# A change to a kernel

A Trainium2 kernel in raw Bass. Each change is traced through the code before it is run; then its result is given, and at the end why.

## The inputs

From the reference program:

~~~python
D_MODEL = 1024
BATCH = 1
SEQ = 256
DEPTH = 2
MEM_TOKENS = 256
GRID_W = 64
A_HEADS = 4
A_HEAD_DIM = D_MODEL // 8
A_WIDTH = A_HEADS * A_HEAD_DIM
A_CONV = 5
A_CHUNK = 128
B_HEADS = 8
B_HEAD_DIM = D_MODEL // 16
B_WIDTH = B_HEADS * B_HEAD_DIM
NA_ROWS = 8
NA_COLS = 16
C_HEADS = 8
C_HEAD_DIM = D_MODEL // 16
C_WIDTH = C_HEADS * 2 * C_HEAD_DIM
Q_BLOCK = 128
X_HEADS = 4
X_HEAD_DIM = D_MODEL // X_HEADS
FFN_HIDDEN = -(-8 * D_MODEL // (3 * 256)) * 256
ROPE_THETA = 10000.0
LN_EPS = 1e-5
DEEPNORM_ALPHA = (2 * DEPTH) ** 0.25
DEEPNORM_BETA = (8 * DEPTH) ** -0.25
N_EVEN = (DEPTH + 1) // 2
N_ODD = DEPTH // 2
EVEN_IN = 4 * A_WIDTH + 4 * A_HEADS + 3 * B_WIDTH
STATE_NEG = -1e30
MEM_LEN = 256
BLOCK_Q = 128
H_A = 8
DH_A = 64
DC_A = 128
H_IDX = 8
DH_IDX = 64
TOPK_MAX = 256
H_SB = 8
DH_SB = 64
C_CONV = 512
CONV_W = 3
W_A = H_A * DH_A
W_SB = H_SB * DH_SB
W_BRANCH = 512
N_BRANCH = 3
H_X = 4
DH_X = 128
D_FF = 2816
N_BUCKETS = 32
MAX_DISTANCE = 128
N_LN = 4
def setup_inputs(seed=0):
    out = dict(first_inputs(seed))
    for name, value in second_inputs(seed + 1).items():
        if name != "x":
            out[name + "_2"] = value
    return out
def setup_inputs(seed=0):
    import zlib
    import numpy as np
    out = dict(_drawn_inputs(seed))
    spreads = {}
    factors = {'even_rpb': 8.0,
     'odd_lambda': 6.864,
     'odd_subln_g': 7.336,
     'b_gate_2': 8.0,
     'kv_norm_g_2': 8.0,
     'rel_bias_2': 8.0}
    for name, (base, spread) in spreads.items():
        noise = np.random.default_rng([zlib.crc32(name.encode()), seed]).standard_normal(out[name].shape)
        drawn = base * np.exp(spread * noise) if base else spread * noise
        out[name] = __import__('jax').numpy.asarray(drawn.astype(out[name].dtype))
    for name, factor in factors.items():
        out[name] = (out[name] * factor).astype(out[name].dtype)
    return out
~~~

## The kernel

This version passes the check below. Parts that the changes do not touch are left out, as marked.

~~~python
from contextlib import ExitStack
import numpy as np
import concourse.bass as bass
from concourse import mybir
F32 = mybir.dt.float32
F32R = mybir.dt.float32r
ALU = mybir.AluOpType
ACT = mybir.ActivationFunctionType
AX = mybir.AxisListType.X
P = 128
D = 1024
KC = D // P
S = 256
TB = S // P
TILE = 2048
RAW, PARTS = 3, 3
# ... lines 17 to 19 left out
EPS = 1e-5
# ... lines 21 to 27 left out
CONST = {}
# ... lines 29 to 34 left out
def shape_constants():
# ... lines 36 to 45 left out
    rot = np.zeros((P, P))
# ... lines 47 to 54 left out
    c["cos"] = np.tile(np.cos(ang), (4, 1))
    c["sin"] = np.tile(np.sin(ang), (4, 1))
# ... lines 57 to 70 left out
def program(nc, ctx, A, out, LAST=14):
    def sb(name, shape, dt=F32, on=None):
        return (on or ctx).enter_context(nc.sbuf_tensor(name, shape, dt))
    def sem(name):
        return ctx.enter_context(nc.semaphore(name))
    x = sb("x", [P, TB, D])
    z = sb("z", [P, TB, D])
    xh = sb("xh", [P, KC, S], F32R)
    xl = sb("xl", [P, KC, S], F32R)
# ... lines 80 to 85 left out
    oh = sb("oh", [P, KC, S], F32R)
    ol = sb("ol", [P, KC, S], F32R)
# ... lines 88 to 91 left out
    ident = sb("ident", [P, P])
    ones = sb("ones", [P, P])
    prob = sb("prob", [P, 2, 512])
    probT = sb("probT", [P, 2, 512])
    logit = sb("logit", [P, 2, 512])
# ... lines 97 to 144 left out
    oc = sb("oc", [P, 640], F32, st)
    rq = sb("rq", [P, 16, S], F32, st)
    rt = sb("rt", [P, 3, 512], F32, st)
    rs = sb("rs", [P, 2, 512], F32, st)
    dv = sb("dv", [P, TB, D], F32, st)
    lamt = sb("lamt", [P, 4, 64], F32, st)
    lam = sb("lam", [P, 8], F32, st)
    on = sb("on", [P, 8, TB, P], F32, st)
    osq = sb("osq", [P, 2, TB * P], F32, st)
    oss = sb("oss", [P, 3, 8 * TB], F32, st)
# ... lines 155 to 184 left out
    ps = [ctx.enter_context(nc.psum_tensor(f"bank{b}", [P, 512], F32)) for b in range(8)]
# ... lines 186 to 190 left out
    def sig(name):
        if name not in named:
            named[name] = sem(name)
        return named[name]
    weight_tiles = []
    where = {}
    uses = [0] * 8
    given = [0] * 8
    turn = {"acc": 0, "work": 0}
    halves = {}
    def result(name):
        b, n, _, _ = where[name]
        return ps[b], b, n
    SUB = []
    for layer in range(2):
        for kind in (("even", "odd")[layer], "cross", "ffn"):
            SUB.append((kind, 1, layer, 0))
    for layer in range(2):
        for kind, which in (("ffn", 0), ("merge", 0), ("cross", 0), ("ffn", 1)):
# ... lines 210 to 215 stand in the diff
        if block_no == 1:
            return A["ffn_w_gu"][layer], A["ffn_w_down"][layer]
        return A["ffn_w_in_2"][layer, which], A["ffn_w_out_2"][layer, which]
    def norm_of(j):
        kind, blk, layer, which = SUB[j]
        if blk == 1:
            return A["ln_g"][layer, j % 3], A["ln_b"][layer, j % 3], 1.0
        n = (j - 6) % 4
        return A["ln_g_2"][layer, n], A["ln_b_2"][layer, n], 0.5 if kind == "ffn" else 1.0
    def cross_of(blk, layer):
        if blk == 1:
            return A["mem"][0], A["mem_wq"][layer], A["mem_wkv"][layer], A["mem_wo"][layer], 2
        return A["mem_2"][0], A["xa_wq_2"][layer], A["xa_wkv_2"][layer], A["xa_wo_2"][layer], 1
    def cross_after(j):
        return j + 1 < LAST and SUB[j + 1][0] == "cross"
    half_names, copies, in_banks, mem_start = [], [], [], {}
    def await_halves(eng, n):
        eng.wait_ge(sig("part_high"), n)
        b, _, _, freed = where[half_names[n - 1]] if in_banks[n - 1] else (None,) * 4
# ... lines 235 to 240 left out
    def _(pe):
        owed = [0]
        counted = [0]
        def mm(o, a, b, start, stop, full=None, transpose=False):
            ins = pe.transpose(o, a, b) if transpose else pe.matmul(o, a, b, start=start, stop=stop)
            if full is not None:
                bank = where[full][0]
                where[full][2] = min(len(weight_tiles) - 1, counted[0])
                ins.then_inc(bank_full[bank], 1)
            elif owed[0]:
                ins.then_inc(sig("weights_used"), owed[0])
                counted[0] += owed[0]
                owed[0] = 0
        def take(name, ring="work", frees=1):
            b = turn[ring] % 4 + (4 if ring == "work" else 0)
            turn[ring] += 1
            if given[b]:
                pe.wait_ge(bank_free[b], given[b])
            given[b] += frees
            uses[b] += 1
            assert name not in where, name
            where[name] = [b, uses[b], 0, given[b]]
            return ps[b]
        def await_read(*names):
            for name in names:
                pe.wait_ge(bank_free[where[name][0]], where[name][3])
        def weights(pieces, nk):
            n = len(weight_tiles)
            w = sum(piece.shape[-1] for piece in pieces)
            weight_tiles.append((pieces, nk, w))
            pe.wait_ge(sig("w_high"), n + 1)
            pe.wait_ge(sig("w_low"), n + 1)
            s = n % PARTS
            return (wh[:, s, 0:nk * w].rearrange("p (k c) -> p k c", k=nk),
                    wl[:, s, 0:nk * w].rearrange("p (k c) -> p k c", k=nk))
        def three(o, ah, al, bh, bl, first, last, full=None):
            mm(o, ah, bl, first, False)
            mm(o, al, bh, False, False)
            mm(o, ah, bh, False, last, full)
        def parts(name, in_bank=True):
            halves[name] = len(halves)
            half_names.append(name)
            copies.append((copies[-1] if copies else 0) + (not in_bank))
            in_banks.append(in_bank)
        def await_parts(n=None):
            await_halves(pe, len(halves) if n is None else n)
        def proj_T(name, pieces, nk, sh, sl, k0=0, ring="work", frees=1, entry=False):
            h, l = weights(pieces, nk)
            o = take(name, ring, frees)
            for m in range(2):
                for k in range(nk):
                    if entry and m == 0 and k % 4 == 0:
                        await_parts(len(halves) - 1 + k // 4)
                    c = slice(m * P, m * P + P)
# ... lines 295 to 307 stand in the diff
                        tok = slice(t * P, t * P + P)
                        last = k0 + k == k_total - 1
                        three(o[t][:, 0:width], sh[:, k0 + k, tok], sl[:, k0 + k, tok], h[:, k, :], l[:, k, :],
                              k0 + k == 0, last, names[t] if last else None)
                owed[0] += 1
        def to_T(name, src, ring="work"):
            o = take(name, ring)
            for c in range(4):
                mm(o[:, c * P:c * P + P], src[:, c * P:c * P + P], ident[:, :], True, True,
                   name if c == 3 else None, transpose=True)
        def x_to_T(i, blocks=range(TB)):
            for t in blocks:
                if i == 0:
                    pe.wait_ge(sig("x_loaded"), 16)
                for half in range(2):
# ... lines 323 to 325 left out
                    parts(("xT", i, t, half))
        def mem_to_T(j):
            mem_no[0] += 1
            pe.wait_ge(sig("mem_loaded"), 16 * mem_no[0])
            for t in range(TB):
                for half in range(2):
                    to_T(("memT", j, t, half), mem_n[:, t, half * 512:half * 512 + 512])
                    parts(("memT", j, t, half))
        def y_tile(j, W, half, k0, kc):
            if k0 == 0:
                for t in range(TB):
                    take(("y", j, t, half), "acc")
            return weights([W[k0 * P:min(k0 + 4, kc) * P, half * 512:half * 512 + 512]], min(4, kc - k0))
        def y_products(j, t, half, k0, kc, sh, sl, tile):
            h, l = tile
            name = ("y", j, t, half)
            o = ps[where[name][0]]
            for k in range(k0, min(k0 + 4, kc)):
                tok = slice(t * P, t * P + P)
                three(o[:, :], sh[:, k, tok], sl[:, k, tok], h[:, k - k0, :], l[:, k - k0, :], k == 0, k == kc - 1,
                      name if k == kc - 1 else None)
        def y_step(j, W, half, k0, kc, sh, sl):
            tile = y_tile(j, W, half, k0, kc)
            for t in range(TB):
                y_products(j, t, half, k0, kc, sh, sl, tile)
            owed[0] += 1
        def out_proj(j, W, kc, sh, sl, need=None, steps=None):
            if steps is None:
                steps = [(half, k0) for half in range(2) for k0 in range(0, kc, 4)]
            held = 0 if cross_after(j) else 3 if kc > KC else 2
            for half, k0 in steps[:len(steps) - held]:
                if need:
                    need(min(k0 + 4, kc))
                y_step(j, W, half, k0, kc, sh, sl)
                if half == 0 and k0 + 4 >= kc and cross_after(j):
                    mem_start[j + 1] = len(halves)
                    mem_to_T(j + 1)
            tiles = []
            for half, k0 in steps[len(steps) - held:]:
                if need:
                    need(min(k0 + 4, kc))
                tiles.append(y_tile(j, W, half, k0, kc))
                y_products(j, 0, half, k0, kc, sh, sl, tiles[-1])
            for i, (half, k0) in enumerate(steps[len(steps) - held:]):
                if i == held - 1 and j + 1 < LAST:
                    x_to_T(j + 1, [0])
                y_products(j, 1, half, k0, kc, sh, sl, tiles[i])
                owed[0] += 1
            if cross_after(j):
                cross_kv(j + 1)
            elif j + 1 < LAST:
                x_to_T(j + 1, [1])
        def gate_tile(l_, k):
            n, i = divmod(k, 3)
            c0 = 4296 + 1024 * i + n * S
            proj_T(("bgate", l_, n, i), [A["w_mix_in_2"][l_][:, c0:c0 + S]], KC, xh, xl)
        def conv_tile(l_, i):
            what, c0 = (("cc", 3272), ("ch", 3784), ("cb", 2760))[i % 3]
# ... lines 384 to 387 left out
        def cross_kv(j):
            _, blk, layer, _ = SUB[j]
            _, _, wkv, _, c = cross_of(blk, layer)
            await_parts()
# ... lines 392 to 397 left out
        def transposed_probs(u, src):
            pe.wait_ge(sig("prob_ready"), unit[0] + u + 1)
            name = ("T", unit[0] + u)
            o = take(name)
            for kb in range(TB):
                for t in range(TB):
                    mm(o[:, kb * S + t * P:kb * S + t * P + P], src(t, kb), ident[:, :], True, True,
                       name if kb == 1 and t == 1 else None, transpose=True)
        def cross(j):
            _, blk, layer, _ = SUB[j]
            _, wq, _, wo, c = cross_of(blk, layer)
            await_parts()
# ... lines 410 to 414 left out
            steps = [(half, k0) for k0 in range(0, 4 * c, 4) for half in range(2)]
            for t in range(4 + 3):
# ... lines 417 to 428 left out
                if c == 2 and t == 5:
                    await_parts(base + 2)
                    y_step(j, wo, *steps[0], 4 * c, oh, ol)
                if t >= 3:
                    u = t - 3
                    await_read(("T", unit[0] + u))
# ... lines 435 to 444 left out
            await_parts()
            out_proj(j, wo, 4 * c, oh, ol, steps=steps[2:] if c == 2 else steps)
        def ffn(j):
# ... lines 448 to 454 left out
            out_proj(j, wdown, HC, hh, hl, need=lambda k: await_parts(base + (k + 1) // 2))
        def even(j):
            W = A["even_w_in"][0]
            await_parts()
# ... lines 459 to 533 left out
            for t in range(TB):
                for d in range(2):
                    await_read(("ST", d, t))
                    o = take(("num", d, t), "acc")
                    for hd in range(4):
                        mm(o[:, hd * P:hd * P + P], smT[:, d, t, hd, :], av[:, t, hd, 0:P], True, True,
                           ("num", d, t) if hd == 3 else None)
            await_read(("bq", 0), ("bq", 1), ("bk", 0), ("bk", 1), ("bv", 0), ("bv", 1))
            def score(u):
                r = slice(64 * (u % 2), 64 * (u % 2) + 64)
                o = take(("S", unit[0] + u))
                for tb in range(TB):
                    mm(o[:, tb * S:tb * S + S], bq[r, u // 2, tb * P:tb * P + P], bk[r, u // 2, :], True, True,
                       ("S", unit[0] + u) if tb == 1 else None)
            for t in range(TB):
                pe.wait_ge(sig("mlstm_out"), t + 1)
                to_T(("hT", t), logit[:, t, :])
                parts(("aT", t), in_bank=False)
            mlstm_parts = len(halves)
            for t in range(8 + 3):
                if 2 <= t < 10:
                    u = t - 2
                    transposed_probs(u, lambda tb, kb: prob[:, u % 2, tb * S + kb * P:tb * S + kb * P + P])
                if t < 8:
                    score(t)
                if t in (1, 3):
                    await_parts(mlstm_parts)
                    y_step(j, A["even_w_out"][0], t // 2, 0, KC, oh, ol)
                if t >= 3:
                    u = t - 3
                    await_read(("T", unit[0] + u))
                    heads_out(("O", unit[0] + u - u % 2), u, lambda kb: bv[:, kb, u * 64:u * 64 + 64],
                              lambda kb: probT[:, u % 2, kb * S:kb * S + S], "work")
            unit[0] += 8
            await_parts()
            out_proj(j, A["even_w_out"][0], KC, oh, ol, steps=[(0, 4), (1, 4)])
        def heads_out(name, u, v_of, p_of, ring="acc"):
            o = take(name, ring) if u % 2 == 0 else ps[where[name][0]]
            r = slice(64 * (u % 2), 64 * (u % 2) + 64)
            for kb in range(TB):
                mm(o[r, 0:S], v_of(kb), p_of(kb), kb == 0, kb == 1, name if u % 2 and kb == 1 else None)
            if u % 2:
# ... lines 576 to 625 stand in the diff
            await_parts()
            proj_N([("ckv", l_, t) for t in range(TB)], W, 512, P, KC, xh, xl)
            h, l = weights([W[:, 1152:1216], W[:, 1152:1216], W[:, 1216:1224]], KC)
            o = take(("ik", l_))
            for k in range(KC):
                three(o[:, 0:S], h[:, k, 0:P], l[:, k, 0:P], xh[:, k, :], xl[:, k, :], k == 0, k == KC - 1,
                      ("ik", l_) if k == KC - 1 else None)
            o = take(("iw", l_))
            for t in range(TB):
                for k in range(KC):
                    tok = slice(t * P, t * P + P)
                    three(o[:, t * 8:t * 8 + 8], xh[:, k, tok], xl[:, k, tok], h[:, k, P:P + 8], l[:, k, P:P + 8],
                          k == 0, k == KC - 1, ("iw", l_) if t == 1 and k == KC - 1 else None)
            owed[0] += 1
            for n in range(2):
                proj_T(("iq", l_, n), [W[:, 640 + n * S:640 + n * S + S]], KC, xh, xl)
            pe.wait_ge(sig("ckv_normed"), 2 * (l_ + 1))
            o = take(("ckT", l_))
            for t in range(TB):
                mm(o[:, t * P:t * P + P], ckn[:, t, :], ident[:, :], True, True, ("ckT", l_) if t == 1 else None,
                   transpose=True)
            await_read(("ik", l_), ("iq", l_, 0), ("iq", l_, 1))
            for u in range(8):
                r = slice(64 * (u % 2), 64 * (u % 2) + 64)
                o = take(("dot", l_, u))
                for tb in range(TB):
                    mm(o[:, tb * S:tb * S + S], iqT[r, u // 2, tb * P:tb * P + P], ikT[r, :], True, True,
                       ("dot", l_, u) if tb == 1 else None)
            for n in range(2):
                proj_T(("qa", l_, n), [W[:, n * S:n * S + S]], KC, xh, xl)
            for n in range(2):
                proj_T(("qs", l_, n), [W[:, 1224 + n * S:1224 + n * S + S]], KC, xh, xl)
            for n in range(2):
                proj_T(("ks", l_, n), [W[:, 1736 + n * S:1736 + n * S + S]], KC, xh, xl)
            proj_N([("vs", l_, t) for t in range(TB)], W, 2248, 512, KC, xh, xl)
# ... lines 661 to 689 left out
            for t in range(-1, 8 + 4):
# ... lines 691 to 704 left out
                if 3 <= t <= 10:
                    u = t - 3
                    await_read(("T", unit[0] + u))
# ... lines 708 to 723 left out
            await_parts()
# ... lines 725 to 730 left out
            await_parts()
            out_proj(j, A["w_mix_out_2"][l_], KC, oh, ol)
        unit = [0]
# ... lines 734 to 746 left out
    def raw_tile(n):
        _, nk, w = weight_tiles[n]
        return raw[:, n % RAW, 0:nk * w]
    @block.scalar
    def _(act):
# ... lines 752 to 754 left out
        unit = [0]
        def split_to(n):
            while tile[0] <= min(n, len(weight_tiles) - 1):
                t = tile[0]
                act.wait_ge(raw_full[t % RAW], raw_done[t])
                if t >= PARTS:
                    act.wait_ge(sig("weights_used"), t - PARTS + 1)
                _, nk, w = weight_tiles[t]
                act.activation(wh[:, t % PARTS, 0:nk * w], raw_tile(t), ACT.Copy).then_inc(sig("w_high"), 1)
                tile[0] += 1
        def ahead(name, look=PARTS - 1):
            split_to(where[name][2] + look)
        def get(name, look=PARTS - 1):
            b, n, _, _ = where[name]
            ahead(name, look)
            act.wait_ge(bank_full[b], n)
            return ps[b]
        def await_read(name):
            act.wait_ge(bank_free[where[name][0]], where[name][3])
        def free(name, ins):
            ins.then_inc(bank_free[where[name][0]], 1)
        def link(ins):
            step[0] += 1
            ins.then_inc(sig("act_step"), 1)
            act.wait_ge(sig("act_step"), step[0])
        def high(name, dst, src):
            assert halves[name] == high_no[0], name
            high_no[0] += 1
            act.activation(dst, src, ACT.Copy).then_inc(sig("part_high"), 1)
        def wait(name, n):
            act.wait_ge(sig(name), n)
        def quad(ap):
            return ap.rearrange("p (c s) -> p c s", c=4)
        def two(ap):
            return ap.rearrange("p (c s) -> p c s", c=2)
# ... lines 790 to 794 left out
        def norm(j):
            for t in range(TB):
                ahead(("y", j, 1 if cross_after(j) else t, 1))
                wait("var_ready", 2 * j + t + 1)
                act.activation(mv[:, t, 2:3], mv[:, t, 1:2], ACT.Sqrt).then_inc(sig("std_ready"), 1)
                if j + 1 < LAST and not cross_after(j):
                    x_to_T(j + 1, [t])
        def out_proj(j):
            if cross_after(j):
                for t in range(TB):
                    for half in range(2):
                        name = ("memT", j + 1, t, half)
                        high(name, mh[:, half * 4:half * 4 + 4, t * P:t * P + P], quad(get(name)[:, :]))
            norm(j)
            if cross_after(j):
                c = cross_of(SUB[j + 1][1], 0)[4]
                for n in range(2 * c):
                    name = ("xk", j + 1, n)
                    o = get(name)
                    free(name, act.activation(xk[:, 2 * n:2 * n + 2, :], two(o[:, :]), ACT.Copy))
                x_to_T(j + 1)
        def exps(g, src, dst, k0=0):
# ... lines 817 to 821 left out
        def probs_T(g):
            name = ("T", g)
            o = get(name)
            free(name, act.activation(probT[:, g % 2, :], o[:, :], ACT.Copy))
        def softmax(n_units, biased, after, beside=None):
# ... lines 827 to 847 left out
        def cross(j):
            c = cross_of(SUB[j][1], 0)[4]
            base = unit[0]
            def query(n):
                name = ("xq", j, n)
                o = get(name)
                free(name, act.activation(xq[:, 2 * n:2 * n + 2, :], two(o[:, :]), ACT.Copy,
                                          scale=float((c * P) ** -0.5)))
# ... lines 856 to 876 left out
        def even(j):
# ... lines 878 to 896 left out
            for n in range(2):
                o = get(("bk", n))
                free(("bk", n), act.activation(bk[:, 2 * n:2 * n + 2, :], two(o[:, :]), ACT.Copy))
            ahead("cum")
# ... lines 901 to 904 left out
            act.activation(mm_[:, 5, :, :, :], mm_[:, 5, :, :, :], ACT.Exp, scale=-1.0).then_inc(sig("mlstm_small"), 1)
# ... lines 906 to 912 left out
            for d in range(2):
                for half in range(2):
                    name = ("KV", d, half)
                    o = get(name)
                    free(name,
                           act.activation(cn[:, d, 2 * half:2 * half + 2, :],
                                          o[:, 0:260].rearrange("p (h e) -> p h e", h=2), ACT.Copy))
            for t in range(TB):
                for d in range(2):
                    name = ("ST", d, t)
                    o = get(name)
                    free(name, act.activation(smT[:, d, t, :, :], quad(o[:, :]), ACT.Copy))
            for t in range(TB):
                await_read(("hT", t))
                wait("distances_stored", 16)
                high(("aT", t), oh[:, 0:4, t * P:t * P + P], quad(probT[:, t, :]))
            base = unit[0]
            def after(u):
                if u % 2:
                    name = ("O", base + u - 1)
                    o = get(name)
                    high(name, oh[:, 4 + u // 2, :], o[:, 0:S])
# ... lines 935 to 960 stand in the diff
            out_proj(j)
        def gate_tile(l_, k):
            n, i = divmod(k, 3)
            name = ("bgate", l_, n, i)
            o = get(name)
            if k >= 10:
                await_read(("branch", l_, (k - 2) // 3, (k - 2) % 3))
            for m in range(2):
                r = ROWS["b_gate_2"] + (l_ * 3 + i) * 8 + 2 * n + m
                ins = act.activation(open_gate(k)[:, m * S:m * S + S], o[:, m * S:m * S + S], ACT.Sigmoid,
                                     bias=pc[:, r:r + 1])
            free(name, ins)
        def conv_tile(l_, i):
            n = i // 3
            if i % 3 == 0:
# ... lines 976 to 978 left out
                free(("cc", l_, n), act.activation(bm[:, 1, :], o[:, :], ACT.Copy))
            elif i % 3 == 2:
                get(("cb", l_, n))
                await_read(("cb", l_, n))
                high(("yc", l_, n), yh[:, 8 + 2 * n:10 + 2 * n, :], two(bm[:, 1, :]))
        def merge(j):
            l_ = SUB[j][2]
            ahead(("ckv", l_, 1))
            wait("ckv_var", l_ + 1)
            act.activation(cks[:, 2:4], cks[:, 0:2], ACT.Sqrt).then_inc(sig("ckv_std"), 1)
            o = get(("ik", l_))
            free(("ik", l_), act.activation(ikT[:, :], o[:, 0:S], ACT.Copy))
            for n in range(2):
                o = get(("iq", l_, n))
                free(("iq", l_, n),
                       act.activation(iqT[:, 2 * n:2 * n + 2, :], two(o[:, :]), ACT.Copy))
# ... lines 995 to 1011 left out
            for t in range(8 + 2):
# ... lines 1013 to 1020 left out
                if 1 <= t <= 8:
                    u = t - 1
                    await_read(("later", l_, u))
                    act.activation(probT[:, u % 2, :], logit[:, u % 2, :], ACT.Exp).then_inc(sig("stick_probs"), 1)
# ... lines 1025 to 1032 left out
            for t in range(-1, 8 + 4):
                if 2 <= t < 10:
                    probs_T(unit[0] + t - 2)
                if 0 <= t < 8:
# ... lines 1037 to 1039 left out
                    exps(g, logit[:, g % 2, :], prob[:, g % 2, :]).then_inc(sig("exp_done"), 1)
# ... lines 1041 to 1064 left out
    def _(dve):
# ... lines 1066 to 1068 left out
        unit = [0]
        biased_no = [0]
        def split_to(n):
            while tile[0] <= min(n, len(weight_tiles) - 1):
                t = tile[0]
                dve.wait_ge(raw_full[t % RAW], raw_done[t])
                dve.wait_ge(sig("w_high"), t + 1)
                if t >= PARTS:
                    dve.wait_ge(sig("weights_used"), t - PARTS + 1)
                _, nk, w = weight_tiles[t]
                dve.tensor_tensor(wl[:, t % PARTS, 0:nk * w], raw_tile(t),
                                  wh[:, t % PARTS, 0:nk * w].bitcast(F32), ALU.subtract)\
                   .then_inc(sig("w_low"), 1)
                tile[0] += 1
        def ahead(name, look=PARTS - 1):
            split_to(where[name][2] + look)
        def get(name, look=PARTS - 1):
            b, n, _, _ = where[name]
            ahead(name, look)
            dve.wait_ge(bank_full[b], n)
            return ps[b]
        def free(name, ins):
            ins.then_inc(bank_free[where[name][0]], 1)
        def await_read(name):
            dve.wait_ge(bank_free[where[name][0]], where[name][3])
        def wait(name, n):
            dve.wait_ge(sig(name), n)
        def link(ins):
            step[0] += 1
            ins.then_inc(sig("dve_step"), 1)
            dve.wait_ge(sig("dve_step"), step[0])
        def low(name, dst, src, hi, from_bank=True):
            assert halves[name] == low_no[0], name
            low_no[0] += 1
            wait("part_high", low_no[0])
            assert in_banks[low_no[0] - 1] == from_bank, name
            ins = dve.tensor_tensor(dst, src, hi.bitcast(F32), ALU.subtract)
            if from_bank:
                free(name, ins)
            else:
                ins.then_inc(sig("part_low"), 1)
        def copy_used(name):
            wait("part_low", copies[halves[name]])
        def quad(ap):
            return ap.rearrange("p (c s) -> p c s", c=4)
        def two(ap):
            return ap.rearrange("p (c s) -> p c s", c=2)
        def along(v, n):
            return v.unsqueeze(2).broadcast_to([P, v.shape[1], n])
# ... lines 1118 to 1124 left out
        def out_proj(j):
# ... lines 1126 to 1144 left out
            for t in range(TB):
# ... lines 1146 to 1155 left out
                for half in range(2):
# ... lines 1157 to 1162 left out
                    dve.scalar_tensor_tensor(x[:, t, f], z[:, t, f], mv[:, t, 3:4], gb[:, 1, f],
                                             ALU.mult, ALU.add).then_inc(sig("x_ready"), 1)
# ... lines 1165 to 1190 left out
                free(("S", g), dve.tensor_tensor(logit[:, g % 2, :], o[:, :], bm[:, g % 2, :], ALU.add))
# ... lines 1192 to 1229 left out
        def even(j):
# ... lines 1231 to 1314 left out
            for d in range(2):
                t2 = 1 - d
                for half in range(2):
# ... lines 1318 to 1320 left out
                    free(name, dve.tensor_tensor(cn[:, d, h2, :], o[:, 0:260].rearrange("p (h e) -> p h e", h=2),
                                                 along(mm_[:, 6, d, t2, h2], 130), ALU.mult))
                    await_read(name)
                link(dve.tensor_tensor(mm_[:, 8, d, t2, :], mm_[:, 8, d, t2, :], cn[:, d, :, P], ALU.add))
# ... lines 1325 to 1327 left out
            link(dve.reciprocal(mm_[:, 9, :, :, :], mm_[:, 9, :, :, :]))
            for t in range(TB):
                for d in range(2):
                    name = ("num", d, t)
                    o = get(name)
                    h_d = quad(prob[:, d, :])
                    rd = along(mm_[:, 9, d, t, :], P)
# ... lines 1335 to 1337 left out
                    else:
                        free(name, dve.tensor_tensor(h_d, quad(o[:, :]), cn[:, d, :, 0:P], ALU.add))
                        await_read(name)
                        link(dve.tensor_tensor(h_d, h_d, rd, ALU.mult))
                dve.tensor_tensor(logit[:, t, :], prob[:, 0, :], prob[:, 1, :], ALU.add)\
                   .then_inc(sig("mlstm_out"), 1)
                wait("mlstm_out", t + 1)
            dve.wait_ge(bank_free[where[("ao", 1)][0]], where[("ao", 1)][3])
            for t in range(TB):
                name = ("hT", t)
                o = get(name)
                free(name, dve.tensor_tensor(quad(probT[:, t, :]), quad(o[:, :]), ao[:, :, t * P:t * P + P], ALU.mult))
            for t in range(TB):
                low(("aT", t), ol[:, 0:4, t * P:t * P + P], quad(probT[:, t, :]), oh[:, 0:4, t * P:t * P + P], False)
            base = unit[0]
            def after(u):
                if u % 2:
                    name = ("O", base + u - 1)
                    o = get(name)
                    low(name, ol[:, 4 + u // 2, :], o[:, 0:S], oh[:, 4 + u // 2, :])
# ... lines 1358 to 1365 stand in the diff
            dve.tensor_reduce(lam[:, 0:2], rt[:, 0, 0:128].rearrange("p (a e) -> p a e", a=2), AX, ALU.add)\
               .then_inc(sig("lam_sums"), 1)
            wait("lam_exp", 1)
            link(dve.tensor_tensor(lam[:, 4:5], lam[:, 3:4], lam[:, 2:3], ALU.subtract))
            link(dve.tensor_scalar(lam[:, 5:6], lam[:, 4:5], -LAM_INIT, None, ALU.add))
            link(dve.tensor_scalar(lam[:, 6:7], pc[:, ROWS["odd_subln_g"]:ROWS["odd_subln_g"] + 1],
# ... lines 1372 to 1397 stand in the diff
                        o = get(("S", g, c))
                        ins = dve.tensor_reduce(nmax[:, g % 2, 2 * c:2 * c + 2], two(o[:, :]), AX, ALU.max,
                                                negate=True)
                    ins.then_inc(sig("neg_max"), 1)
                if 1 <= t <= 8:
                    g = unit[0] + t - 1
                    buf = (prob, logit)[(t - 1) % 2]
                    await_read(("S", g, 0))
                    await_read(("S", g, 1))
                    link(dve.reciprocal(rden[:, g % 2, :], psum_e[:, g % 2, :]))
                    link(dve.tensor_scalar(rden[:, g % 2, 2:4], rden[:, g % 2, 2:4], lam[:, 5:6], None, ALU.mult))
                    for tb in range(TB):
                        sl = slice(tb * S, tb * S + S)
                        ins = dve.tensor_scalar(buf[:, 0, sl], buf[:, 0, sl], rden[:, g % 2, tb:tb + 1], None, ALU.mult)
                    link(ins)
                    for tb in range(TB):
                        sl = slice(tb * S, tb * S + S)
# ... lines 1415 to 1442 stand in the diff
            n = i // 3
            y = two(bm[:, 1, :])
            if i % 3 == 0:
                ahead(("cc", l_, n))
            elif i % 3 == 1:
                name = ("ch", l_, n)
                o = get(name)
                wait("zc_pads", l_ + 1)
                await_read(("cc", l_, n))
                free(name, dve.tensor_tensor(zc[:, :, 2:2 + S], y, two(o[:, :]), ALU.mult))
                await_read(name)
                for tap in range(3):
                    for k in range(2):
# ... lines 1456 to 1459 left out
                        else:
                            ins = dve.scalar_tensor_tensor(y[:, k, :], zc[:, k, tap:tap + S], w, y[:, k, :],
                                                           ALU.mult, ALU.add)
                    link(ins)
            else:
# ... lines 1465 to 1467 left out
                k = slice(8 + 2 * n, 10 + 2 * n)
                low(("yc", l_, n), yl[:, k, :], y, yh[:, k, :], False)
        def merge(j):
# ... lines 1471 to 1477 left out
            link(dve.tensor_reduce(cks[:, 0:2], cksq[:, :, :], AX, ALU.add))
            dve.tensor_scalar(cks[:, 0:2], cks[:, 0:2], 1.0 / P, EPS, ALU.mult, ALU.add).then_inc(sig("ckv_var"), 1)
# ... lines 1480 to 1593 left out
    def _(pool):
        step = [0]
        unit = [0]
        biased = [0]
        mems = [0]
        def await_read(name):
            pool.wait_ge(bank_free[where[name][0]], where[name][3])
        def link(ins):
            step[0] += 1
            ins.then_inc(sig("pool_step"), 1)
            pool.wait_ge(sig("pool_step"), step[0])
        def const(dst, name, width, what):
            c0 = CONST[name][0]
            pool.dma_start(dst, A["consts"][:, c0:c0 + width]).then_inc(sig(what), 16)
# ... lines 1608 to 1623 left out
        def even(j):
            def load(u):
                for r in range(4):
# ... lines 1627 to 1629 left out
                    c0 = (r // 2) * S
                    pool.dma_start(bm[q, u % 2, c0:c0 + S].rearrange("p (a c) -> p a c", a=4), src)\
                        .then_inc(sig(f"bias_loaded{u % 2}"), 16)
            def mask(u):
# ... lines 1634 to 1636 left out
                pool.tensor_tensor(b, b, m, ALU.add).then_inc(sig("bias_ready"), 1)
# ... lines 1638 to 1669 left out
        def merge(j):
# ... lines 1671 to 1675 left out
            pool.dma_start(uv[:, :, :], A["w_uv_2"][l_].rearrange("h c d -> c h d")).then_inc(sig("latent_weights"), 16)
# ... lines 1677 to 1690 left out
            for u in range(8):
# ... lines 1692 to 1694 left out
                for tb in range(TB):
                    c0 = P * (1 - tb)
# ... lines 1697 to 1711 left out
        pool.dma_start(gbias[:, :], A["even_gate_b"][0].partition_broadcast(P)).then_inc(sig("even_loaded"), 16)
        pool.dma_start(brel0[:, :], A["rel_bias_2"]).then_inc(sig("rel_loaded"), 16)
# ... lines 1714 to 1720 left out
    def _(sp):
        c0 = CONST["ident"][0]
        sp.dma_start(ident[:, :], A["consts"][:, c0:c0 + P]).then_inc(sig("ident_loaded"), 16)
        sp.dma_start(x[:, :, :], A["x"][0].rearrange("(t p) d -> p t d", p=P)).then_inc(sig("x_loaded"), 16)
        for t, (pieces, nk, w) in enumerate(weight_tiles):
# ... lines 1726 to 1729 left out
            c0 = 0
            for piece in pieces:
# ... lines 1732 to 1734 left out
                c0 = c1
# ... lines 1736 to 1752 left out
~~~

## The check

Each version is built for the chip and then run in the instruction-level simulator with its race detector on. The run must end, and the outputs must be finite and agree with the reference within bounds. A version can fail by a data race, a semaphore race, a deadlock, NaN or inf, wrong values, a read of memory that it has not written, or a refusal by the build. The simulator fills memory that was never written with NaN and refuses most reads of bytes that still belong to an earlier tile.

## Change 1, to the kernel above

~~~diff
--- before.py
+++ after.py
@@ -210,6 +210,7 @@
             SUB.append((kind, 2, layer, which))
     STICK_GATES = {6: 0, 7: 1, 8: 2, 9: 3}
     LATENT_GATES = {0: 4, 1: 5, 9: 6, 10: 7}
+    ROPE_ORDER = (0, 4, 1, 5, 2, 6, 3, 7)
     def open_gate(k):
         return gs[:, k // 2 + 4 * (k % 2), :] if k < 8 else prob[:, k % 2, :]
     def ffn_weights(block_no, layer, which):
@@ -295,13 +296,14 @@
                     three(o[:, m * S:m * S + S], h[:, k, c], l[:, k, c], sh[:, k0 + k, :], sl[:, k0 + k, :],
                           k == 0, k == nk - 1, name if m == 1 and k == nk - 1 else None)
             owed[0] += 1
-        def proj_N(names, W, c0, width, k_total, sh, sl, ring="work", frees=1, need=None):
-            o = [take(name, ring, frees) for name in names]
+        def proj_N(names, W, c0, width, k_total, sh, sl, steps=None):
             per = min(TILE // width, k_total)
-            for k0 in range(0, k_total, per):
+            for k0 in steps or range(0, k_total, per):
                 nk = min(per, k_total - k0)
-                if need:
-                    need(k0 + nk)
+                if k0 == 0:
+                    for name in names:
+                        take(name)
+                o = [ps[where[name][0]] for name in names]
                 h, l = weights([W[k0 * P:(k0 + nk) * P, c0:c0 + width]], nk)
                 for t in range(TB):
                     for k in range(nk):
@@ -576,50 +578,69 @@
                 parts(name)
         def odd(j):
             W = A["odd_w_in"][0]
-            for n in range(8 + 1):
-                if n < 8:
-                    proj_T(("rp", n), [W[:, n * S:n * S + S]], KC, xh, xl, entry=n == 0)
-                if n >= 1:
-                    await_read(("rp", n - 1))
-                    if n == 1:
-                        pe.wait_ge(sig("odd_loaded"), 16)
-                    o = take(("rot", n - 1), "acc")
-                    mm(o[:, :], oc[:, 0:P], rs[:, (n - 1) % 2, :], True, True, ("rot", n - 1))
-            for half in range(2):
-                proj_N([("dv", t, half) for t in range(TB)], W, 2048 + half * 512, 512, KC, xh, xl)
-            await_read(*[("dv", t, half) for t in range(TB) for half in range(2)])
-            pe.wait_ge(sig("rope_done"), 8)
-            for t in range(8 + 2):
+            wo = A["odd_w_out"][0]
+            def rope_tile(i):
+                n = ROPE_ORDER[i]
+                proj_T(("rp", i), [W[:, n * S:n * S + S]], KC, xh, xl, entry=i == 0)
+            def rotate(i):
+                await_read(("rp", i))
+                if i == 0:
+                    pe.wait_ge(sig("odd_loaded"), 16)
+                o = take(("rot", i), "acc")
+                mm(o[:, :], oc[:, 0:P], rs[:, i % 2, :], True, True, ("rot", i))
+            def values(half, steps=None):
+                proj_N([("dv", t, half) for t in range(TB)], W, 2048 + half * 512, 512, KC, xh, xl, steps)
+            def normed_to_T(units):
+                for u in units:
+                    pe.wait_ge(sig("diff_normed"), u + 1)
+                    o = take(("OT", u))
+                    for tb in range(TB):
+                        mm(o[:, tb * P:tb * P + P], on[:, u, tb, :], ident[:, :], True, True,
+                           ("OT", u) if tb == 1 else None, transpose=True)
+                    parts(("OT", u), in_bank=False)
+            rope_tile(0)
+            rope_tile(1)
+            rotate(0)
+            rope_tile(2)
+            rotate(1)
+            values(0)
+            rotate(2)
+            for t in range(8 + 3):
+                if 2 <= t < 10:
+                    u = t - 2
+                    buf = (prob, logit)[u % 2]
+                    transposed_probs(u, lambda tb, kb: buf[:, 0, tb * S + kb * P:tb * S + kb * P + P])
                 if t < 8:
+                    pe.wait_ge(sig("rope_done"), 2 * (t // 2) + 2)
                     for c in range(2):
                         r = slice(64 * c, 64 * c + 64)
                         o = take(("S", unit[0] + t, c))
                         for tb in range(TB):
                             mm(o[:, tb * S:tb * S + S], rq[r, t, tb * P:tb * P + P], rq[r, 8 + t, :], True, True,
                                ("S", unit[0] + t, c) if tb == 1 else None)
-                if 1 <= t <= 8:
-                    u = t - 1
-                    buf = (prob, logit)[u % 2]
-                    transposed_probs(u, lambda tb, kb: buf[:, 0, tb * S + kb * P:tb * S + kb * P + P])
-                if t >= 2:
-                    u = t - 2
-                    await_read(("T", unit[0] + u))
+                if t + 3 < 8:
+                    rope_tile(t + 3)
+                elif t + 3 < 10:
+                    values(1, [4 * (t - 5)])
+                if t >= 3:
+                    u = t - 3
+                    await_read(("T", unit[0] + u), ("dv", 0, u // 4), ("dv", 1, u // 4))
                     o = take(("O", unit[0] + u), "acc")
                     for tb in range(TB):
                         for kb in range(TB):
                             mm(o[:, tb * P:tb * P + P], probT[:, u % 2, kb * S + tb * P:kb * S + tb * P + P],
                                dv[:, kb, u * P:u * P + P], kb == 0, kb == 1,
                                ("O", unit[0] + u) if tb == 1 and kb == 1 else None)
-            for u in range(8):
-                pe.wait_ge(sig("diff_normed"), u + 1)
-                o = take(("OT", u))
-                for tb in range(TB):
-                    mm(o[:, tb * P:tb * P + P], on[:, u, tb, :], ident[:, :], True, True,
-                       ("OT", u) if tb == 1 else None, transpose=True)
-                parts(("OT", u), in_bank=False)
+                if t + 3 < 8:
+                    rotate(t + 3)
+            normed_to_T(range(4))
+            await_parts()
+            y_step(j, wo, 0, 0, KC, oh, ol)
+            normed_to_T(range(4, 8))
+            y_step(j, wo, 1, 0, KC, oh, ol)
             unit[0] += 8
             await_parts()
-            out_proj(j, A["odd_w_out"][0], KC, oh, ol)
+            out_proj(j, wo, KC, oh, ol, steps=[(0, 4), (1, 4)])
         def merge(j):
             _, _, l_, _ = SUB[j]
             W = A["w_mix_in_2"][l_]
@@ -935,26 +956,39 @@
             softmax(8, True, after)
             out_proj(j)
         def odd(j):
+            ahead(("rp", 0))
             wait("lam_sums", 1)
             act.activation(lam[:, 2:4], lam[:, 0:2], ACT.Exp).then_inc(sig("lam_exp"), 1)
-            for n in range(8):
-                o = get(("rp", n))
-                if n >= 2:
-                    wait("rope_done", n - 1)
-                free(("rp", n), act.activation(rs[:, n % 2, :], o[:, :], ACT.Copy,
-                                                            scale=0.125 if n < 4 else 1.0))
-            for t in range(8 + 1):
+            def rope_tile(i):
+                o = get(("rp", i))
+                if i >= 2:
+                    wait("rope_done", i - 1)
+                free(("rp", i), act.activation(rs[:, i % 2, :], o[:, :], ACT.Copy,
+                                               scale=0.125 if ROPE_ORDER[i] < 4 else 1.0))
+            def deviations(half):
+                wait("diff_var", half + 1)
+                v = slice(8 * half, 8 * half + 8)
+                act.activation(oss[:, 1, v], oss[:, 0, v], ACT.Sqrt).then_inc(sig("diff_std"), 1)
+            for i in range(3):
+                rope_tile(i)
+            for t in range(8 + 2):
+                if t >= 2:
+                    probs_T(unit[0] + t - 2)
                 if t < 8:
                     g = unit[0] + t
                     for c in range(2):
                         src = get(("S", g, c))
                         wait("neg_max", g + 1)
                         free(("S", g, c), exps(g, src, (prob, logit)[t % 2][:, c, :], k0=2 * c))
-                if t >= 1:
-                    probs_T(unit[0] + t - 1)
-            wait("diff_var", 1)
-            act.activation(oss[:, 1, :], oss[:, 0, :], ACT.Sqrt).then_inc(sig("diff_std"), 1)
+                if t + 3 < 8:
+                    rope_tile(t + 3)
+                if t == 7:
+                    ahead(("O", unit[0] + 4))
+                    deviations(0)
+            ahead(("O", unit[0] + 7))
+            deviations(1)
             for u in range(8):
+                ahead(("OT", u))
                 await_read(("OT", u))
                 high(("OT", u), oh[:, u, :], osq[:, u % 2, :])
             unit[0] += 8
@@ -1358,8 +1392,8 @@
             softmax(8, True, after)
             out_proj(j)
         def odd(j):
+            ahead(("rp", 0))
             wait("lam_loaded", 16)
-            wait("odd_loaded", 16)
             lt = lamt[:, :, :].rearrange("p (a b) e -> p a b e", b=2)
             link(dve.tensor_tensor(rt[:, 0, 0:128].rearrange("p (a e) -> p a e", a=2), lt[:, :, 0, :], lt[:, :, 1, :],
                                    ALU.mult))
@@ -1372,26 +1406,48 @@
                                    1.0 - LAM_INIT, None, ALU.mult))
             cos = oc[:, 128:384].unsqueeze(1).broadcast_to([P, 2, S])
             sin = oc[:, 384:640].unsqueeze(1).broadcast_to([P, 2, S])
-            for n in range(8 + 1):
-                if n < 8:
-                    split_to(where[("rp", n)][2] + PARTS - 1)
-                if n >= 1:
-                    k = n - 1
-                    name = ("rot", k)
-                    o = get(name)
-                    if k:
-                        wait("rope_done", k)
-                    free(name, dve.tensor_tensor(two(rt[:, 0, :]), two(o[:, :]), sin, ALU.mult))
-                    link(dve.tensor_tensor(two(rt[:, 1, :]), two(rs[:, k % 2, :]), cos, ALU.mult))
-                    await_read(name)
-                    dve.tensor_tensor(rq[:, 2 * k:2 * k + 2, :], two(rt[:, 0, :]), two(rt[:, 1, :]), ALU.add)\
-                       .then_inc(sig("rope_done"), 1)
-            for half in range(2):
+            def rope(k):
+                name = ("rot", k)
+                ahead(("rp", k))
+                o = get(name)
+                n = ROPE_ORDER[k]
+                if k == 0:
+                    wait("odd_loaded", 16)
+                else:
+                    wait("rope_done", k)
+                free(name, dve.tensor_tensor(two(rt[:, 0, :]), two(o[:, :]), sin, ALU.mult))
+                link(dve.tensor_tensor(two(rt[:, 1, :]), two(rs[:, k % 2, :]), cos, ALU.mult))
+                await_read(name)
+                dve.tensor_tensor(rq[:, 2 * n:2 * n + 2, :], two(rt[:, 0, :]), two(rt[:, 1, :]), ALU.add)\
+                   .then_inc(sig("rope_done"), 1)
+            def values(half):
                 for t in range(TB):
                     name = ("dv", t, half)
                     o = get(name)
                     free(name, dve.tensor_copy(dv[:, t, half * 512:half * 512 + 512], o[:, :]))
-            for t in range(8 + 2):
+            def variances(half):
+                v = slice(8 * half, 8 * half + 8)
+                dve.tensor_scalar(oss[:, 0, v], oss[:, 2, v], 1.0 / P, EPS, ALU.mult, ALU.add)\
+                   .then_inc(sig("diff_var"), 1)
+            def norm_heads(half):
+                wait("diff_std", half + 1)
+                v = slice(8 * half, 8 * half + 8)
+                link(dve.reciprocal(oss[:, 2, v], oss[:, 1, v]))
+                for u in range(4 * half, 4 * half + 4):
+                    dve.tensor_tensor(on[:, u, :, :], on[:, u, :, :], along(oss[:, 2, 2 * u:2 * u + 2], P), ALU.mult)\
+                       .then_inc(sig("diff_normed"), 1)
+            def normed(u):
+                name = ("OT", u)
+                o = get(name)
+                if u >= 2:
+                    copy_used(("OT", u - 2))
+                free(name, dve.tensor_scalar(osq[:, u % 2, :], o[:, 0:S], lam[:, 6:7], None, ALU.mult))
+                low(name, ol[:, u, :], osq[:, u % 2, :], oh[:, u, :], False)
+            rope(0)
+            rope(1)
+            values(0)
+            rope(2)
+            for t in range(8 + 3):
                 if t < 8:
                     g = unit[0] + t
                     for c in range(2):
@@ -1415,28 +1471,28 @@
                         ins = dve.scalar_tensor_tensor(buf[:, 0, sl], buf[:, 1, sl], rden[:, g % 2, 2 + tb:3 + tb],
                                                        buf[:, 0, sl], ALU.mult, ALU.add)
                     ins.then_inc(sig("prob_ready"), 1)
-                if t >= 2:
-                    u = t - 2
+                if t == 6:
+                    values(1)
+                if t >= 3:
+                    u = t - 3
                     name = ("O", unit[0] + u)
                     o = get(name)
                     free(name, dve.tensor_copy(on[:, u, :, :], two(o[:, 0:2 * P])))
                     await_read(name)
                     link(dve.tensor_tensor(two(osq[:, u % 2, :]), on[:, u, :, :], on[:, u, :, :], ALU.mult))
                     link(dve.tensor_reduce(oss[:, 2, 2 * u:2 * u + 2], two(osq[:, u % 2, :]), AX, ALU.add))
-            dve.tensor_scalar(oss[:, 0, :], oss[:, 2, :], 1.0 / P, EPS, ALU.mult, ALU.add)\
-               .then_inc(sig("diff_var"), 1)
-            wait("diff_std", 1)
-            link(dve.reciprocal(oss[:, 2, :], oss[:, 1, :]))
-            for u in range(8):
-                dve.tensor_tensor(on[:, u, :, :], on[:, u, :, :], along(oss[:, 2, 2 * u:2 * u + 2], P), ALU.mult)\
-                   .then_inc(sig("diff_normed"), 1)
-            for u in range(8):
-                name = ("OT", u)
-                o = get(name)
-                if u >= 2:
-                    copy_used(("OT", u - 2))
-                free(name, dve.tensor_scalar(osq[:, u % 2, :], o[:, 0:S], lam[:, 6:7], None, ALU.mult))
-                low(name, ol[:, u, :], osq[:, u % 2, :], oh[:, u, :], False)
+                if t + 3 < 8:
+                    rope(t + 3)
+                if t == 6:
+                    variances(0)
+                if t == 7:
+                    norm_heads(0)
+            variances(1)
+            for u in range(4):
+                normed(u)
+            norm_heads(1)
+            for u in range(4, 8):
+                normed(u)
             unit[0] += 8
             out_proj(j)
         def conv_tile(l_, i):
~~~

### Trace

1. Hunks in order.
 - `ROPE_ORDER` is added, a permutation of 0..7.
 - `proj_N` loses `ring`, `frees` and `need`, gains `steps`, and takes its banks only when `k0 == 0`.
 - PE `odd`: the rope tiles, rotations, values, scores, transposes and outputs are interleaved. Of these, the work-ring takes are `rp`, `dv`, `S`, `T`, `OT`; the acc-ring takes are `rot`, `O`. Semaphores include `rope_done`, `prob_ready`, `diff_normed`, `weights_used`. Two `y_step` calls move ahead of `out_proj`.
 - ACT `odd`: `rope_tile` and `deviations(half)` are split up, and `ahead` calls are added.
 - DVE `odd`: `rope`, `values`, `variances` and `norm_heads` are spread in and around the loop, with `normed` after it; `odd_loaded` moves to `k == 0`.

2. Does the rope permutation deliver the heads that the scores read? `rope(k)` writes `rq[:, 2 * n:2 * n + 2, :]` with `n = ROPE_ORDER[k]`. k=0 gives rows 0,1, k=1 gives 8,9, k=2 gives 2,3, k=3 gives 10,11, and k=7 gives 14,15. Score t reads rows t and 8+t after `pe.wait_ge(sig("rope_done"), 2 * (t // 2) + 2)`. t=0 and 1 need 2, t=2 and 3 need 4, t=6 and 7 need 8; each value covers both rows. The scale test `ROPE_ORDER[i] < 4` still selects the query tiles. Closed.

3. Is `rs` overwritten early? ACT tile i waits `rope_done >= i - 1`, so rope(i-2) has finished. That rope follows `get(name)` on rot(i-2), the PE reader of the same slot. Tile 2 waits for 1 and tile 7 waits for 6. Closed by `wait("rope_done", i - 1)`.

4. Do the weight splits stall in the early part? Counting the odd block's tiles from 0: rp0..2 are 0..2, `values(0)` is 3 and 4, rp3..7 are 5..9, `values(1)` is 10 and 11, and the two `y_step` calls are 12 and 13. ACT's `get(rp2)` splits through 4 before it waits for `rope_done` 1, and `get(S(0,0))` splits through 6 (recorded index 4 plus 2). DVE's `get(rot1)` splits through 4, so tiles 3 and 4 are ready for `values(0)`. Splitting tile 4 needs `weights_used` 2, issued by rp2's first product. The printed lines show no cycle here.

5. Are `prob`, `logit` and `probT` reused safely? ACT runs `probs_T(t - 2)` before `exps` for t. Its get of T(t-2) follows the PE transposes that read the same parity of buffer, so the overwrite is ordered. On PE, O(u) at t=u+3 precedes T(u+2) at t=u+4. The Trainium skill's tensor-engine page states that matmuls start and complete in program order, so ACT's later copy into `probT[:, u % 2, :]`, after T(u+2) is full, follows that read. Closed.

6. Do the statistics halves line up? At DVE t=6 the loop handles O(3), then `variances(0)` reads columns 0..7, which are u=0..3. Each column write is linked. ACT's `deviations(0)` at t=7 waits `diff_var` 1, and `norm_heads(0)` at t=7 waits `diff_std` 1. Had PE reached that far, the order would hold. Closed as to data.

7. Does the bank ring tolerate a projection spread over two iterations? The line is `b = turn[ring] % 4 + (4 if ring == "work" else 0)`, and a take first does `pe.wait_ge(bank_free[b], given[b])`, then `given[b] += frees`. Calling the bank of `rp0` W0, the work ring runs as follows.
 - Before the loop: rp0 W0, rp1 W1, rp2 W2, dv(0,0) W3, dv(1,0) W0.
 - t=0: S00 W1, S01 W2, rp3 W3.
 - t=1: S10 W0, S11 W1, rp4 W2.
 - t=2: T0 W3, S20 W0, S21 W1, rp5 W2.
 - t=3: T1 W3, S30 W0, S31 W1, rp6 W2.
 - t=4: T2 W3, S40 W0, S41 W1, rp7 W2.
 - t=5: T3 W3, S50 W0, S51 W1, then `values(1, [0])` takes dv(0,1) W2 and dv(1,1) W3.
 - t=6: T4 W0, S60 W1, S61 W2.
 The `rot` and `O` takes name `"acc"`, so they do not move this ring.

8. Is W2 free when S61 asks for it? dv(0,1) was its last holder, and its take put one more into `given[W2]`. S61 therefore waits for dv(0,1)'s release. The only release of that name is DVE's `values(1)`: `free(name, dve.tensor_copy(dv[:, t, half * 512:half * 512 + 512], o[:, :]))`, after `o = get(name)`, which waits `bank_full`.

9. When does PE fill dv(0,1)? In `proj_N`, `last = k0 + k == k_total - 1`, with `k_total` 8. The step `[4 * (t - 5)]` at t=5 is `[0]`, which is truthy and so is not replaced by the full range. It covers k=0..3, and `last` is never true, so `full` stays None. The filling product has k=7, in the step `[4]`, issued by `values(1, [4 * (t - 5)])` at t=6. In the source that call stands below the score block with S61. PE is one instruction stream, so it cannot pass the wait in `take`.

10. Could another instruction raise W2's semaphore to that count? Every counted free matches a take: rp2, S01, rp4, rp5, rp6 and rp7 each contribute one on this bank within the block, and dv(0,1) contributes the last. The printed frees of those names are single. ACT frees `rp` and `S` once each, and `S` after the exponentials. The count thus stops one short of `given[W2]`.

11. Do the other engines offer an escape? DVE at t=6 first needs `get` of S(6,0) and S(6,1); the second is never filled, so it may not even reach `values(1)`. If it did, it would wait on dv(0,1). ACT blocks on S(6,1). The cycle closes within PE itself: S61's wait needs a fill that lies later in PE's own queue. The distance dv(0,1), dv(1,1), T4, S60, S61 is exactly four takes on a four-bank ring, independent of the starting phase.

12. Remaining places, briefly. `values(0)` runs both steps without another take between them, so it is safe. The two early `y_step` calls take acc banks, and `steps=[(0, 4), (1, 4)]` matches them, in the way `even` does. No earlier unordered access was found in the printed lines. The odd sub-block belongs to the run, since layer 1 uses `"odd"` and `LAST` is 14. The forecast is that the tensor queue stops at the take for `("S", unit[0] + 6, 1)` on every schedule, a hang ahead of any comparison of values.

Verdict before the run: it deadlocks (chance of passing: 3 in 100).

### Result

The version deadlocked.

~~~text
DeadlockException: Deadlock detected!
simulate(): machine quiescent with 18 timeline(s) still parked — deadlock:
  Core 0: ACT waits for DVE, DVE waits for PE, PE waits for ACT.
  Core 0: ACT is stuck at I-18276 (Activation, kernel.py:839): neg_max (Sem158) is 18 and must be >= 19. DVE I-21295 (TensorReduce, kernel.py:1455) would add 1, but DVE is stuck at it; 29 more instructions would add to it.
  Core 0: DVE is stuck at I-21295 (TensorReduce, kernel.py:1455): bank_full7 (Sem107) is 36 and must be >= 38. PE I-3991 (Matmult, kernel.py:246) would add 1, but comes 1 instruction after I-3990, where PE is stuck; 103 more instructions would add to it.
  Core 0: PE is stuck at I-3990 (Matmult, kernel.py:246): bank_free7 (Sem115) is 36 and must be >= 37. ACT I-18281 (Activation, kernel.py:839) would add 1, but comes 4 instructions after I-18276, where ACT is st
~~~

## Trying a fix

Steps 7 to 11 found it: PE's `bank_free7` >= 37 is S61's take on W2 behind the unfilled dv(0,1). ACT's `neg_max` >= 19 and DVE's `bank_full7` >= 38 follow. Both `values(1)` steps must run at t=5, and DVE must free them before `get` of S61.

~~~diff
--- before.py
+++ after.py
@@ -621,6 +621,6 @@
                 if t + 3 < 8:
                     rope_tile(t + 3)
-                elif t + 3 < 10:
-                    values(1, [4 * (t - 5)])
+                elif t == 5:
+                    values(1)
                 if t >= 3:
                     u = t - 3
@@ -1472,5 +1472,5 @@
                                                        buf[:, 0, sl], ALU.mult, ALU.add)
                     ins.then_inc(sig("prob_ready"), 1)
-                if t == 6:
+                if t == 5:
                     values(1)
                 if t >= 3:
~~~

PE now fills dv(0,1) and dv(1,1) before the takes of t=6, and DVE releases them before reducing S60 and S61. Tiles 10 and 11 are already split: rp7 records index 9, plus 2. The take order is unchanged. Past the loop, OT0 splits through 13 and OT4 through 14, which covers the early `y_step` calls. The remaining risk is that tail, which the hang hid, and the left-out lines of `out_proj`. Chance of passing: 85 in 100.

The patched version passed the check.

The run confirms the hang is gone and the loop tail, with the early `y_step` calls, passes; the patched version was not run on a chip. It cures the fault without extra waits. The try's "must run at t=5" is too strong: a fill before S(6,1)'s take and a release before DVE's reduction of S(6,1) suffice. Given up is tile 11's place in t=6, and the `steps` argument of `values` and `proj_N` is now idle. Neither moved call was tested alone.

## Why change 1 failed

The deciding rule is that one engine's stream waits in order: a take must not return to a bank whose filling product stands later in that same stream. It comes from the code, where `take` waits on `bank_free`, and from the message. Before the change, `proj_N` ran both steps without a take between them, and the value projections ended before the first score, which protected these lines. A chip would hang too, since the Trainium skill's hang page names unsatisfiable semaphore waits as a cause.

The trace in hindsight. The forecast was right, and by the real cause. Steps 7 to 9 decided it. Recounting confirms seven takes on W2 within the block, ending with `dv(0,1)`, and a counter one short.

Step 11 is false at "ACT blocks on S(6,1)": ACT blocks earlier, at S(6,0)'s `wait("neg_max", g + 1)`, since DVE posts it only after both reductions. That does not alter the cycle. Step 11's doubt whether DVE reaches `values(1)` is settled: it stops at the S(6,1) reduction. So DVE's call, which stood below that reduction, also had to move in the patched version.

To carry over. When a change splits an accumulation over loop iterations, count the takes on its bank ring between taking the bank and the filling product on the same engine; a take that returns to that bank before the fill hangs. Check too that the engine that frees the bank does so before it waits for the returning take's fill.
